# A change to a kernel

A Trainium2 kernel in raw Bass. Each change is traced through the code before it is run; then its result is given, and at the end why.

## The inputs

From the reference program:

~~~python
D_MODEL = 1024
BATCH = 1
SEQ = 256
DEPTH = 2
CHUNK = 64
N_META = 16
Q_BLOCK = 128
EPS = 1e-6
ROPE_THETA = 10000.0
RET_HEADS = 4
RET_QK_DIM = 128
RET_V_DIM = 128
RET_QK_W = RET_HEADS * RET_QK_DIM
RET_WIDTH = RET_HEADS * RET_V_DIM
MLA_HEADS = 4
MLA_NOPE = 128
MLA_ROPE = 64
MLA_V = 128
MLA_Q_RANK = 256
MLA_KV_RANK = 128
MLA_WIDTH = MLA_HEADS * MLA_V
MIX_WIDTH = RET_WIDTH + MLA_WIDTH
IN_SIZES = (RET_QK_W, RET_QK_W, RET_WIDTH, RET_WIDTH, MLA_Q_RANK, MLA_KV_RANK, MLA_ROPE)
D_IN = sum(IN_SIZES)
IN_SPLITS = tuple(int(s) for s in np.cumsum(IN_SIZES)[:-1])
D_FF = 3584
N_EXPERTS = 8
TOP_K = 2
N_DENSE = (DEPTH + 1) // 2
N_MOE = DEPTH // 2
kernel_name = "hybrid_retention_mla_moe_chunk_causal"
_drawn_inputs = setup_inputs
def setup_inputs(seed: int = 0) -> dict:
    key = jax.random.key(seed)
    ks = jax.random.split(key, 24)
    f32 = jnp.float32
    def nrm(k, shape, fan_in):
        return jax.random.normal(k, shape, f32) * (fan_in ** -0.5)
    def gain(k, shape):
        return 1.0 + 0.02 * jax.random.normal(k, shape, f32)
    return {
        "x": jax.random.normal(ks[0], (BATCH, SEQ, D_MODEL), f32),
        "meta_tokens": jax.random.normal(ks[1], (N_META, D_MODEL), f32),
        "attn_norm": gain(ks[2], (DEPTH, D_MODEL)),
        "w_in": nrm(ks[3], (DEPTH, D_MODEL, D_IN), D_MODEL),
        "q_norm": gain(ks[4], (DEPTH, MLA_Q_RANK)),
        "w_uq": nrm(ks[5], (DEPTH, MLA_Q_RANK, MLA_HEADS * (MLA_NOPE + MLA_ROPE)), MLA_Q_RANK),
        "kv_norm": gain(ks[6], (DEPTH, MLA_KV_RANK)),
        "w_ukv": nrm(ks[7], (DEPTH, MLA_KV_RANK, MLA_HEADS * (MLA_NOPE + MLA_V)), MLA_KV_RANK),
        "ret_out_gain": gain(ks[8], (DEPTH, RET_WIDTH)),
        "mla_out_gain": gain(ks[9], (DEPTH, MLA_WIDTH)),
        "w_out": nrm(ks[10], (DEPTH, MIX_WIDTH, D_MODEL), MIX_WIDTH),
        "ffn_norm": gain(ks[11], (DEPTH, D_MODEL)),
        "dense_w_gate": nrm(ks[12], (N_DENSE, D_MODEL, D_FF), D_MODEL),
        "dense_w_up": nrm(ks[13], (N_DENSE, D_MODEL, D_FF), D_MODEL),
        "dense_w_down": nrm(ks[14], (N_DENSE, D_FF, D_MODEL), D_FF),
        "router_w": nrm(ks[15], (N_MOE, D_MODEL, N_EXPERTS), D_MODEL),
        "moe_w_gate": nrm(ks[16], (N_MOE, N_EXPERTS, D_MODEL, D_FF), D_MODEL),
        "moe_w_up": nrm(ks[17], (N_MOE, N_EXPERTS, D_MODEL, D_FF), D_MODEL),
        "moe_w_down": nrm(ks[18], (N_MOE, N_EXPERTS, D_FF, D_MODEL), D_FF),
        "final_norm": gain(ks[19], (D_MODEL,)),
    }
def setup_inputs(seed=0):
    import zlib
    import numpy as np
    out = dict(_drawn_inputs(seed))
    spreads = {}
    factors = {'ret_out_gain': 4.641, 'final_norm': 8.163, 'q_norm': 3.572, 'ffn_norm': 3.396}
    for name, (base, spread) in spreads.items():
        noise = np.random.default_rng([zlib.crc32(name.encode()), seed]).standard_normal(out[name].shape)
        drawn = base * np.exp(spread * noise) if base else spread * noise
        out[name] = __import__('jax').numpy.asarray(drawn.astype(out[name].dtype))
    for name, factor in factors.items():
        out[name] = (out[name] * factor).astype(out[name].dtype)
    return out
~~~

## The kernel

This version passes the check below. Parts that the changes do not touch are left out, as marked.

~~~python
from contextlib import ExitStack
import numpy as np
import concourse.bass as bass
from concourse import mybir
F32 = mybir.dt.float32
F32R = mybir.dt.float32r
I32 = mybir.dt.int32
ALU = mybir.AluOpType
ACT = mybir.ActivationFunctionType
AX = mybir.AxisListType
P = 128
D = 1024
DK = D // P
META = 16
FRAMES = 256
L = META + FRAMES
CHUNK = 64
EPS = 1e-6
HEADS = 4
QR, KVR = 256, 128
ROPE = 64
SCALE = (P + ROPE) ** -0.5
DFF = 3584
EXPERTS = 8
CAP = 128
BIG = 1e30
SCRATCH = 13632
GAIN_AT = 10144
UNIT = 2048
SLOTS = 6
HSLOTS = 3
MOE_SLOTS = SLOTS + 1
AHEAD = HSLOTS - 1
UQ_COLS, UKV_COLS = 1536, 1024
DECAY, MASK = 384, 416
T1_COLS, T2_COLS = HEADS * DECAY + MASK, HEADS * L
ATTN_UNITS = 18
CHUNKS = DFF // 256
FFN_UNITS = 3 * CHUNKS
DENSE_AT = ATTN_UNITS
ATTN1_AT = ATTN_UNITS + FFN_UNITS
MOE_AT = 2 * ATTN_UNITS + FFN_UNITS
N_UNITS = MOE_AT + EXPERTS * FFN_UNITS
MOE_CHUNKS = DFF // 512
ROUNDS = FRAMES // CAP
PASSES = ROUNDS * EXPERTS
SLOT_COLS = PASSES + 1
U_UQ, U_UKV, U_RV, U_RG, U_T1, U_T2, U_WO = 6, 7, 8, 10, 12, 13, 14
G_ATTN, G_FFN, G_RET, G_MLA, G_Q, G_KV, G_COLS = 0, 16, 32, 40, 48, 52, 54
C_COS, C_SIN, C_COS64, C_SIN64 = 0, L, 2 * L, 3 * L
C_ID = 4 * L
C_TRI, C_IOTA = C_ID + P, C_ID + 2 * P
C_LOW = C_IOTA + CAP
C_PACK = C_LOW + EXPERTS * EXPERTS
C_ROW = C_PACK + 7 * P // 4
C_COLS = C_ROW + HEADS * P
TILES = [(META, P), (META + P, P), (0, META)]
OUTS = (["ckv", "kpe", "cq0", "cq1", "q0", "sckv", "scq", "q1", "q2", "q3", "k0", "k1", "k2", "k3",
         "qn0", "qn1", "qpe0", "qn2", "qpe1", "qn3", "kn0", "kn1", "kn2", "kn3", "v0", "v1", "v2",
         "rT0", "rT1", "rT2", "rT3", "rv0", "rv1", "rv2", "g0", "yM0", "g1", "yM1", "g2", "yM2", "yM3", "yR0", "sM", "yR1", "yR2", "bM0", "bM1", "bM2", "bM3",
         "yR3", "g3", "sR", "bR0", "bR1", "bR2", "bR3"])
N_OUTS = len(OUTS)
GROUPS = [(0, 4), (4, 6), (6, 7), (7, 8)]
ROPES = ["kpe", "q0", "q1", "q2", "q3", "k0", "k1", "k2", "k3", "qpe0", "qpe1"]
N_ROPES = len(ROPES)
DIRECT = (U_UQ, U_UKV, U_T1, U_T2)
def ffn_order():
    order = [("g", 0), ("u", 0)]
    for c in range(1, CHUNKS):
        order += [("g", c), ("u", c), ("d", c - 1)]
    return order + [("d", CHUNKS - 1)]
def moe_order():
    order = [(kind, 0, i) for kind in "gu" for i in range(2)]
    for c in range(1, MOE_CHUNKS):
        order += [(kind, c, i) for kind in "gu" for i in range(2)] + [("d", c - 1, i) for i in range(2)]
    return order + [("d", MOE_CHUNKS - 1, i) for i in range(2)]
FFN_ORDER = ffn_order()
FFN_POS = {key: n for n, key in enumerate(FFN_ORDER)}
MOE_ORDER = moe_order()
def is_direct(n):
    return (n - (ATTN1_AT if n >= ATTN1_AT else 0)) in DIRECT
SPLIT_OF = {}
DIRECT_OF = {}
for _n in range(MOE_AT):
    _t = DIRECT_OF if is_direct(_n) else SPLIT_OF
    _t[_n] = len(_t)
MOE_SPLIT = len(SPLIT_OF)
UNIT_OF = {v: k for k, v in SPLIT_OF.items()} | {MOE_SPLIT + n: MOE_AT + n for n in range(AHEAD)}
def build(nc, stream, h0, gains, router_w, fnorm, consts, out):
    with ExitStack() as ctx:
        def sb(name, shape, dt=F32):
            return ctx.enter_context(nc.sbuf_tensor(name, shape, dt))
        def sem(name):
            return ctx.enter_context(nc.semaphore(name))
        ring = sb("ring", [P, SLOTS, UNIT])
        w_hi = sb("w_hi", [P, HSLOTS, UNIT], F32R)
        w_lo = sb("w_lo", [P, HSLOTS, UNIT], F32R)
        hT = sb("hT", [P, DK, L])
# ... lines 99 to 102 left out
        half_a, half_b, half_c = [
            [parts[:, a:a + 4 * L].rearrange("p (k t) -> p k t", k=4) for a in (at, at + 4 * L)] for at in (0, 8 * L, 16 * L)]
        ad = parts[:, 16 * L:24 * L].rearrange("p (b f t) -> p b f t", b=4, f=2)
        ad_hi, ad_lo = [ad[:, 0], ad[:, 1]], [ad[:, 2], ad[:, 3]]
# ... lines 107 to 128 left out
        hn_rows = nc.dram_tensor("hn_rows", (FRAMES, D), F32).ap()
        acc_rows = nc.dram_tensor("acc_rows", (FRAMES + CAP, D), F32).ap()
        slot_rows = nc.dram_tensor("slot_rows", (P * SLOT_COLS, 2), I32).ap()
        at = [0]
        def carve(n):
            a = scratch[:, at[0]:at[0] + n]
            at[0] += n
            assert at[0] <= SCRATCH, at[0]
            return a
        def carve3(a, b):
            return carve(a * b).rearrange("p (a b) -> p a b", a=a)
        qT, kT, rg = carve3(HEADS, L), carve3(HEADS, L), carve3(HEADS, L)
        qn, kn = carve3(HEADS, L), carve3(HEADS, L)
        rv, vm = carve3(3, 512), carve3(3, 512)
        qpe, kpe, ckv, cq = carve3(2, L), carve(L), carve(L), carve3(2, L)
        raw = carve3(3, L)
        turned = rg[:, 0:3, :]
        rot = carve(L)
        std = carve3(HEADS, L)
        STx, STy = carve3(2, DECAY), carve3(2, L)
        at[0] = 0
        a_dense, sil_dense = carve3(2, L), carve3(2, L)
        at[0] = 0
        acc = carve3(2, D)
        hn_tok = carve3(2, D)
        sil_moe, a_moe = carve(512), carve(512)
        ye = carve(D)
        G = carve3(2, CAP)
        GWT = carve(FRAMES)
# ... lines 158 to 168 left out
        dev_tok = carve3(2, 4)
        assert at[0] <= GAIN_AT
        gain_row = scratch[:, GAIN_AT:GAIN_AT + D]
        x_rows = scratch[:, GAIN_AT + D:GAIN_AT + 2 * D]
# ... lines 173 to 177 left out
        bank = [ctx.enter_context(nc.psum_tensor(f"bank{i}", [P, 512], F32)) for i in range(8)]
# ... lines 179 to 218 left out
        def col(c, n=P):
            return c_sb[:, c:c + n]
        ident, tri = col(C_ID), col(C_TRI)
        def gain(c):
            return g_sb[:, c:c + 1]
        def slot(unit):
            return ring[:, unit % SLOTS, :]
        def moe_slot(m):
            s = m % MOE_SLOTS
            return ring[:, s, :] if s < SLOTS else hT[:, :, :].rearrange("p k t -> p (k t)")[:, 0:UNIT]
        def moe_arrivals(m):
            s = m % MOE_SLOTS
            return 16 * ((MOE_AT // SLOTS if s < SLOTS else 0) + m // MOE_SLOTS + 1)
        def arrived(eng, unit):
            eng.wait_ge(slot_in[unit % SLOTS], 16 * (unit // SLOTS + 1))
        def split(eng, unit):
            n = SPLIT_OF[unit]
            eng.wait_ge(split_lo, n + 1)
            return w_hi[:, n % HSLOTS, :], w_lo[:, n % HSLOTS, :]
        def base_of(layer):
            return 0 if layer == 0 else ATTN1_AT
        def o_(name, layer):
            return layer * N_OUTS + OUTS.index(name)
        def norm_bank(n):
            return bank[(7, 4, 7)[n]]
        def row(n, k):
            h = rows_in_halves[n][k // 4]
            return h[0][:, k % 4, :], h[1][:, k % 4, :]
        def row_gain(n, k):
            return gain((G_ATTN if n % 2 == 0 else G_FFN) + DK * (n // 2) + k)
        def p_of(h):
            return sq[:, h * 2 * L:h * 2 * L + MASK + META]
        used_cols = {U_UQ: UQ_COLS, U_UKV: UKV_COLS, U_T1: T1_COLS, U_T2: T2_COLS}
        block = ctx.enter_context(nc.Block())
        @block.sync
        def _(sp):
            def load(n, cols=UNIT):
                if n >= SLOTS:
                    old = n - SLOTS
                    if is_direct(old):
                        sp.wait_ge(direct_used, DIRECT_OF[old] + 1)
                    else:
                        sp.wait_ge(split_lo, SPLIT_OF[old] + 1)
                sp.dma_start(ring[:, n % SLOTS, 0:cols], stream[n, :, 0:cols]).then_inc(slot_in[n % SLOTS], 16)
            sp.dma_start(g_sb[:, :], gains).then_inc(gains_in, 16)
            def load_rows(q):
                sp.dma_start(hT[:, 2 * q:2 * q + 2, :], h0[:, 2 * q:2 * q + 2, :]).then_inc(x_in[q], 16)
            def load_half(j):
                c = slice(j * UNIT // 2, (j + 1) * UNIT // 2)
                sp.dma_start(ring[:, 0, c], stream[0, :, c]).then_inc(slot_in[0] if j else first_in, 16)
# ... lines 269 to 278 left out
            for n in range(3, MOE_AT):
                b = n - ATTN1_AT if n >= ATTN1_AT else n
                load(n, used_cols.get(b, UNIT) if b < ATTN_UNITS else UNIT)
                if n == ATTN1_AT + U_T2:
                    sp.wait_ge(rope_done, 2 * N_ROPES)
                    sp.dma_start(gain_row, fnorm[:, 1, :]).then_inc(gain_in, 16)
            def load_round(r):
                with sp.Fori(0, EXPERTS) as e:
                    it = r * EXPERTS + e
                    for m in range(FFN_UNITS):
                        if m == SLOTS:
                            sp.wait_ge(tok_free, 4)
                        before = SLOTS if 2 <= m < SLOTS else MOE_SLOTS
                        sp.wait_ge(split_lo, it * FFN_UNITS + (MOE_SPLIT + m - before + 1))
                        sp.dma_start(moe_slot(m), stream[e * FFN_UNITS + (MOE_AT + m), :, :]).then_inc(slot_in[m % MOE_SLOTS], 16)
# ... lines 294 to 350 left out
            def rows_of(n):
                pool.indirect_dma_start(
                    out=x_rows, out_offset=None, in_=hn_rows,
                    in_offset=bass.IndirectOffsetOnAxis(ap=slot_sb[:, n, 0:1], axis=0),
                    bounds_check=FRAMES - 1, oob_is_err=False).then_inc(rows_in, 16)
            def add_rows(n):
                pool.indirect_dma_start(
                    out=acc_rows, out_offset=bass.IndirectOffsetOnAxis(ap=slot_sb[:, n, 0:1], axis=0),
                    in_=ye, in_offset=None, compute_op=ALU.add).then_inc(acc_out, 16)
            def passes(first):
                for n in range(first, first + EXPERTS):
                    pool.wait_ge(gt_done, 2 * n + 2)
                    rows_of(n + 1)
                    if n:
                        pool.wait_ge(ye_ready, n + 1)
                        add_rows(n - 1)
            def take_back(count):
                pool.wait_ge(acc_out, 32 + 16 * (count - 1))
                pool.dma_start(acc[:, :, :], acc_rows[0:FRAMES, :].rearrange("(t p) d -> p t d", t=2)).then_inc(acc_in, 16)
# ... lines 370 to 378 left out
        def _(pe):
            used_up = []
            def release(i, inc):
                if inc is not None:
                    i.then_inc(inc, 1)
                elif used_up:
                    i.then_inc(*used_up.pop(0))
                return i
            def mm(dst, lhsT, rhs, start, stop, inc=None):
                return release(nc.tensor.matmul(dst, lhsT, rhs, start=start, stop=stop), inc)
            def turn(dst, src, inc=None):
                n = src.shape[0]
                return release(nc.tensor.transpose(dst, src, ident[0:n, 0:n]), inc)
            def mm3(dst, sta, mov, start, stop, inc=None):
                mm(dst, sta[0], mov[0], start, False)
                mm(dst, sta[1], mov[0], False, False)
                mm(dst, sta[0], mov[1], False, stop, inc)
            def keep_clock(count, b=6):
                for _ in range(count):
                    mm(bank[b][:, 0:P], ones, ones, True, True)
            def square_sum(n):
                pe.wait_ge(sq_summed, n + 1)
                mm(norm_bank(n)[:, 0:L], ones, sq3[:, 3, :], True, True, ms_done)
            def attention(layer):
                u0 = base_of(layer)
                def rot_bank(name, cols=L):
                    o = o_(name, layer)
                    if o >= 4:
                        pe.wait_ge(out_free, o - 3)
                    return bank[o % 4][:, 0:cols]
                def proj(name, unit, half):
                    dst = rot_bank(name)
                    w = [x.rearrange("p (k c) -> p k c", k=DK)[:, :, half * P:(half + 1) * P] for x in split(pe, u0 + unit)]
                    for k in range(DK):
                        mm3(dst, [x[:, k, :] for x in w], row(2 * layer, k), k == 0, k == DK - 1,
                            out_done if k == DK - 1 else None)
                    if half:
                        used_up.append((w_used, 1))
# ... lines 417 to 431 left out
                def ones_sum(name, srcs):
                    dst = rot_bank(name)
                    for i, x in enumerate(srcs):
                        mm(dst, ones, x, i == 0, i == len(srcs) - 1, out_done if i == len(srcs) - 1 else None)
                def up_q(name):
                    tile = int(name[-1]) + (2 if name[1] == "n" else 0)
                    dst = rot_bank(name)
                    if name == "qn0":
                        arrived(pe, u0 + U_UQ)
                        pe.wait_ge(c_ready, 3 * layer + 3)
                    w = slot(u0 + U_UQ)[:, 0:UQ_COLS].rearrange("p (k c) -> p k c", k=2)
                    for k in range(2):
                        mm(dst, w[:, k, tile * P:(tile + 1) * P], cq[:, k, :], k == 0, k == 1, out_done if k else None)
                def tok_rows(src, t):
                    p0, n = TILES[t]
                    return src[:, p0:p0 + n]
# ... lines 448 to 470 left out
                def prob_transposes(h):
                    x, y = pair(h)
                    pe.wait_ge(p2_ready, HEADS * layer + h + 1)
                    p = p_of(h)
                    a, b, m = p[:, 0:META + P], p[:, META + P:MASK], p[0:META, MASK:MASK + META]
                    turn(x[:, 0:P], a[:, META:META + P])
                    turn(x[:, P:2 * P], b[:, META:META + P])
                    turn(x[:, 2 * P:3 * P], b[:, META + P:L])
                    turn(y[0:META, 0:META], m)
                    turn(y[0:META, META:META + P], a[:, 0:META])
                    turn(y[0:META, META + P:L], b[:, 0:META], pt_done)
                def retention_scores(h):
                    x, y = pair(HEADS + h)
                    mm(x[:, 0:2 * P], kT[:, h, META:META + P], qT[:, h, META:L], True, True)
                    mm(x[:, 2 * P:3 * P], kT[:, h, META + P:L], qT[:, h, META + P:L], True, True)
                    mm(y[0:META, 0:L], kT[:, h, 0:META], qT[:, h, :], True, True, rs_done)
                def weigh(name, u, vals):
                    h = u % HEADS
                    dst = rot_bank(name)
                    if u < HEADS:
                        pe.wait_ge(pt_free, HEADS * layer + h + 1)
                    else:
                        pe.wait_ge(decayed, HEADS * layer + h + 1)
                    if u == 0:
                        pe.wait_ge(out_free, o_("rv2", layer) + 1)
                    if u == 2 * HEADS - 1:
                        used_up.append((direct_used, 2))
                    c = slice(h * P, (h + 1) * P)
                    b = u % 2
                    mm(dst, vals[0:META, 2, c], STy[0:META, b, :], True, False)
                    mm(dst[:, META:L], vals[:, 0, c], STx[:, b, 0:2 * P], False, False)
                    mm(dst[:, META + P:L], vals[:, 1, c], STx[:, b, 2 * P:3 * P], False, True, out_done)
                def pack_sum(name, odd):
                    dst = rot_bank(name)
                    pe.wait_ge(out_free, o_("yR3" if odd else "yM3", layer) + 1)
                    for h in range(HEADS):
                        mm(dst, col(C_PACK + 96 - 32 * h), sq3[:, 2 * h + odd, :], h == 0, h == HEADS - 1,
                           out_done if h == HEADS - 1 else None)
                def spread(name):
                    odd, h = name[1] == "R", int(name[2])
                    dst = rot_bank(name)
                    pe.wait_ge(pack_ready, 2 * layer + odd + 1)
                    q = slice(32 * h, 32 * h + 32)
                    mm(dst, col(C_ROW + h * P)[q, :], sq3[q, 2 * odd, :], True, True, out_done)
                proj_first(("ckv", "kpe"))
                proj("cq0", 1, 0)
                square_sum(2 * layer)
                pe.wait_ge(const_in, 16)
                proj("cq1", 1, 1)
                proj("q0", 2, 0)
                pe.wait_ge(out_free, o_("cq1", layer) + 1)
                ones_sum("sckv", [sq3[:, 0, :]])
                ones_sum("scq", [sq3[:, 1, :], sq3[:, 2, :]])
                for r, name in enumerate(ROPES[2:9], start=1):
                    proj(name, 2 + r // 2, r % 2)
                for name in OUTS[OUTS.index("qn0"):OUTS.index("kn0")]:
                    up_q(name)
                used_up.append((direct_used, 1))
                arrived(pe, u0 + U_UKV)
                w = slot(u0 + U_UKV)
                for h in range(HEADS):
                    mm(rot_bank(f"kn{h}"), w[:, h * P:(h + 1) * P], ckv, True, True, out_done)
                for t in range(3):
                    dst = rot_bank(f"v{t}", 512)[0:TILES[t][1], :]
                    mm(dst, tok_rows(ckv, t), w[:, 512:1024], True, True, out_done)
                used_up.append((direct_used, 1))
                latent_scores(0)
                latent_scores(1)
                for h in range(HEADS):
                    proj(f"rT{h}", U_RV + h // 2, h % 2)
                    if h in (1, 2):
                        latent_scores(1 + h)
                prob_transposes(0)
                for t in range(3):
                    p0, rows = TILES[t]
                    dst = rot_bank(f"rv{t}", 512)
                    pe.wait_ge(out_free, o_("rT3", layer) + 1)
                    for h in range(HEADS):
                        turn(dst[0:rows, h * P:(h + 1) * P], std[:, h, p0:p0 + rows], out_done if h == HEADS - 1 else None)
                proj("g0", U_RG, 0)
                prob_transposes(1)
                weigh("yM0", 0, vm)
                proj("g1", U_RG, 1)
                prob_transposes(2)
                weigh("yM1", 1, vm)
                proj("g2", U_RG + 1, 0)
                prob_transposes(3)
                weigh("yM2", 2, vm)
                retention_scores(0)
                weigh("yM3", 3, vm)
                retention_scores(1)
                weigh("yR0", 4, rv)
                pack_sum("sM", 0)
                retention_scores(2)
                weigh("yR1", 5, rv)
                retention_scores(3)
                weigh("yR2", 6, rv)
                spread("bM0")
                spread("bM1")
                spread("bM2")
                spread("bM3")
                weigh("yR3", 7, rv)
                proj("g3", U_RG + 1, 1)
                pack_sum("sR", 1)
                def wo(d, heads, last):
                    w = [x.rearrange("p (k c) -> p k c", k=DK)[:, :, (d % 2) * P:(d % 2 + 1) * P]
                         for x in split(pe, u0 + U_WO + d // 2)]
                    for k in heads:
                        if d == 0 and k < HEADS:
                            pe.wait_ge(mix_ready, 5 * layer + 2 + k)
                        m = [x[:, k % 4, p0:L] for x in (ret_parts if k < HEADS else mla_parts)[layer]]
                        inc = wo_done if last and k == 3 else mla_read if (d, k) == (DK - 1, DK - 1) else None
                        mm3(bank[(d + 4) % 8][:, p0:L], [x[:, k, :] for x in w], m, k == 4, last and k == 3, inc)
                    if last and d % 2:
                        used_up.append((w_used, 1))
                p0 = 0 if layer == 0 else META
                latent, retained = range(4, 8), range(4)
                pe.wait_ge(decayed, HEADS * (layer + 1))
                pe.wait_ge(mix_ready, 5 * layer + 1)
                for d in range(3):
                    wo(d, latent, False)
                for h in range(HEADS):
                    spread(f"bR{h}")
                wo(3, latent, False)
                pe.wait_ge(out_free, (layer + 1) * N_OUTS)
                wo(4, latent, False)
                wo(5, latent, False)
                for d in range(6):
                    wo(d, retained, True)
                if layer == 0:
                    wo(6, latent, False)
                    wo(7, latent, False)
                    wo(6, retained, True)
                    wo(7, retained, True)
                else:
                    wo(6, [*latent, *retained], True)
                    tokens(0)
                    wo(7, [*latent, *retained], True)
                    tokens(1)
            def tokens(part):
                added = 8 + DK * CHUNKS
                k0, k1 = (0, 6) if part == 0 else (6, 8)
                if part == 0:
                    pe.wait_ge(rw_ready, 1)
                for k in range(k0, k1):
                    pe.wait_ge(h_added, added + k + 1)
                    if k == 0:
                        pe.wait_ge(h_added, added + 6)
                    for t in range(2):
                        p0 = TILES[t][0]
                        mm(bank[t][:, 0:EXPERTS], hT[:, k, p0:p0 + P], rw_gain[:, k, :],
                           k == 0, k == DK - 1, lg_done if t == 1 and k == DK - 1 else None)
                for t in range(2):
# ... lines 624 to 664 left out
            def routing():
                pe.wait_ge(sel_ready, 1)
                pe.wait_ge(h_added, 16 + DK * CHUNKS)
                b = bank[2]
                mm(b[:, 0:8], tri, sel[:, 0, :], True, True)
                mm(b[:, 8:16], ones, sel[:, 0, :], True, False)
                mm(b[:, 8:16], tri, sel[:, 1, :], False, True)
                mm(b[:, 16:24], ones, sel[:, 0, :], True, False)
                mm(b[:, 16:24], ones, sel[:, 1, :], False, True, pos_done)
            def gather_first():
                pe.wait_ge(tok_free, 4)
                pe.wait_ge(g_ready, 1)
                for d in range(DK):
                    if d % 4 == 0:
                        pe.wait_ge(tokhn_ready, 2 * (d // 4) + 2)
                    for t in range(2):
                        mm(bank[7 - d // 4][:, (d % 4) * CAP:(d % 4 + 1) * CAP], hn_tok[:, t, d * P:(d + 1) * P],
                           G[:, t, :], t == 0, t == 1, gt_done if d % 4 == 3 and t == 1 else None)
            def turn_rows(it):
                pe.wait_ge(rows_in, it * 16 + 16)
                for d in range(DK):
                    turn(bank[7 - d // 4][:, (d % 4) * CAP:(d % 4 + 1) * CAP], x_rows[:, d * P:(d + 1) * P],
                         gt_done if d % 4 == 3 else None)
# ... lines 688 to 698 left out
                def ready(key):
                    m = MOE_SPLIT + MOE_ORDER.index(key)
                    pe.wait_ge(split_lo, it * FFN_UNITS + (m + 1))
                    return w_hi[:, m % HSLOTS, :], w_lo[:, m % HSLOTS, :]
# ... lines 703 to 712 left out
                def turn_hidden(c):
                    pe.wait_ge(e_af, it * MOE_CHUNKS + c + 1)
                    for f in range(4):
                        turn(bank[6 if c < MOE_CHUNKS - 1 else 3][:, f * CAP:(f + 1) * CAP], a_moe[:, f * P:(f + 1) * P],
                             at_done if f == 3 else None)
# ... lines 718 to 759 left out
        def _(act):
            A = nc.scalar.activation
            def high(n):
                arrived(act, UNIT_OF[n])
                if n >= HSLOTS:
                    act.wait_ge(w_used, n - HSLOTS + 1)
                A(w_hi[:, n % HSLOTS, :], slot(UNIT_OF[n]), ACT.Copy).then_inc(split_hi, 1)
            def high_half(j):
                act.wait_ge(slot_in[0] if j else first_in, 16)
                c = slice(j * UNIT // 2, (j + 1) * UNIT // 2)
                A(w_hi[:, 0, c], ring[:, 0, c], ACT.Copy).then_inc(split_hi if j else first_hi, 1)
            def row_high(n, k):
                if n:
                    act.wait_ge(h_added, [0, 0, 8 + DK * (CHUNKS - 1)][n] + k + 1)
                elif k % 2 == 0:
                    act.wait_ge(x_in[k // 2], 16)
                if n == 1 and k == 4:
                    act.wait_ge(mla_read, 1)
                A(row(n, k)[0], hT[:, k, :], ACT.Copy, scale=row_gain(n, k)).then_inc(row_hi, 1)
            def row_square(k):
                A(sq3[:, k, :], hT[:, k, :], ACT.Square).then_inc(sq_ready, 1)
            def row_root(n):
                act.wait_ge(ms_done, n + 1)
                A(std[:, 3, :], norm_bank(n)[:, 0:L], ACT.Sqrt, bias=eps_sb[:, 0:1], scale=1.0 / D).then_inc(std_ready, 1)
# ... lines 784 to 798 left out
            def attention(layer):
                def src(name, rows=P, cols=L):
                    o = o_(name, layer)
                    act.wait_ge(out_done, o + 1)
                    return bank[o % 4][0:rows, 0:cols]
                b = SPLIT_OF[base_of(layer)]
                def keep(name, dst, rows=P, cols=L):
                    A(dst, src(name, rows, cols), ACT.Copy).then_inc(out_free, 1)
                def keep_square(name, dst, sq_dst):
                    s = src(name)
                    A(dst, s, ACT.Copy)
                    A(sq_dst, s, ACT.Square).then_inc(out_free, 1)
                def mean(name, dst, n):
                    A(dst, src(name), ACT.Copy, scale=1.0 / n).then_inc(out_free, 1)
                def root(name, dst, n):
                    A(dst, src(name), ACT.Sqrt, bias=eps_sb[:, 0:1], scale=1.0 / n).then_inc(out_free, 1)
# ... lines 815 to 825 left out
                def exps(h):
                    act.wait_ge(p1_ready, HEADS * layer + h + 1)
                    p = p_of(h)
                    for t, (rows, c0, c1) in enumerate([(P, 0, META + P), (P, META + P, MASK), (META, MASK, MASK + META)]):
                        x = A(p[0:rows, c0:c1], p[0:rows, c0:c1], ACT.Exp, bias=nmx[0:rows, h, t:t + 1], scale=SCALE,
                              accum_out=sums[0:rows, h, t:t + 1])
                    x.then_inc(exp_done, 1)
                def tables(h):
                    act.wait_ge(pt_done, HEADS * layer + h + 1)
                    x, y = bank[4 + 2 * (h % 2)], bank[5 + 2 * (h % 2)]
                    A(STx[:, h % 2, :], x[:, 0:3 * P], ACT.Copy)
                    A(STy[0:META, h % 2, :], y[0:META, 0:L], ACT.Copy).then_inc(pt_free, 1)
# ... lines 838 to 876 left out
                for name in OUTS[OUTS.index("g0"):]:
                    h = int(name[-1]) if name[-1].isdigit() else 0
                    if name[0] == "g":
                        keep(name, rg[:, h, :])
                        if h == 0:
                            tables(0)
# ... lines 883 to 900 left out
                    elif name == "sR":
                        high(b + 12)
                        act.wait_ge(rg_scaled, 2 * layer + 2)
                        A(rg[:, :, :], rg[:, :, :], ACT.Silu).then_inc(silu_g, 1)
                for h in range(HEADS):
                    act.wait_ge(mixf_ready, 5 * layer + 2 + h)
# ... lines 907 to 919 left out
                def copy(n):
                    part, t = n // 2, n % 2
                    A(acc[:, t, part * 512:(part + 1) * 512], bank[4 + n][:, :], ACT.Copy).then_inc(tok_free, 1)
                def square(n):
                    part, t = n // 2, n % 2
                    act.wait_ge(tok_done, n + 1)
                    A(sq[:, n * 512:(n + 1) * 512], bank[4 + n][:, :], ACT.Square,
                      accum_out=dev_tok[:, t, part:part + 1]).then_inc(tok_square, 1)
# ... lines 928 to 937 left out
            def scatter_copy(it):
                act.wait_ge(w_used, it * FFN_UNITS + MOE_SPLIT)
                act.wait_ge(acc_out, it * 16 + 16)
                A(ye[:, 0:512], bank[4][:, :], ACT.Copy, scale=slot_gate[:, it, :])
                A(ye[:, 512:1024], bank[5][:, :], ACT.Copy, scale=slot_gate[:, it, :]).then_inc(ye_ready, 1)
            def take(n):
                for j in range(2):
                    act.wait_ge(gt_done, n * 2 + j + 1)
                    A(x_hi[:, 4 * j:4 * j + 4, :], bank[7 - j][:, :].rearrange("p (a b) -> p a b", a=4), ACT.Copy).then_inc(e_xhi, 1)
            def expert(it):
                def high_of(m):
                    n = MOE_SPLIT + m
                    act.wait_ge(slot_in[m % MOE_SLOTS], it * (16 * FFN_UNITS // MOE_SLOTS) + moe_arrivals(m))
                    act.wait_ge(w_used, it * FFN_UNITS + (n - HSLOTS + 1))
                    A(w_hi[:, n % HSLOTS, :], moe_slot(m), ACT.Copy).then_inc(split_hi, 1)
                def hidden(c):
                    act.wait_ge(at_done, it * MOE_CHUNKS + c + 1)
                    A(ae_hi[c % 2], bank[6 if c < MOE_CHUNKS - 1 else 3][:, :], ACT.Copy).then_inc(e_ahi, 1)
# ... lines 956 to 1013 left out
        def _(dve):
            V = nc.vector
            chain = [0]
            def link(ins, inc=None):
                if inc is not None:
                    ins.then_inc(inc, 1)
                    dve.wait_ge(inc, 1)
                    return
                chain[0] += 1
                ins.then_inc(link_sem, 1)
                dve.wait_ge(link_sem, chain[0])
            def low(n):
                dve.wait_ge(split_hi, n + 1)
                V.tensor_tensor(w_lo[:, n % HSLOTS, :], slot(UNIT_OF[n]), w_hi[:, n % HSLOTS, :].bitcast(F32),
                                ALU.subtract).then_inc(split_lo, 1)
            def low_half(j):
                dve.wait_ge(split_hi if j else first_hi, 1)
                c = slice(j * UNIT // 2, (j + 1) * UNIT // 2)
                V.tensor_tensor(w_lo[:, 0, c], ring[:, 0, c], w_hi[:, 0, c].bitcast(F32),
                                ALU.subtract).then_inc(split_lo if j else first_lo, 1)
            def row_low(n, k):
                dve.wait_ge(row_hi, n * DK + k + 1)
                high_part, low_part = row(n, k)
                V.scalar_tensor_tensor(out=low_part, in0=hT[:, k, :], scalar=row_gain(n, k), in1=high_part.bitcast(F32),
                                       op0=ALU.mult, op1=ALU.subtract).then_inc(row_ready, 1)
            def sum_squares(n):
                dve.wait_ge(sq_ready, n * DK + DK)
                link(V.tensor_tensor(sq3[:, 0:4, :], sq3[:, 0:4, :], sq3[:, 4:8, :], ALU.add))
                link(V.tensor_tensor(sq3[:, 2:4, :], sq3[:, 0:2, :], sq3[:, 2:4, :], ALU.add))
                V.tensor_tensor(sq3[:, 3, :], sq3[:, 2, :], sq3[:, 3, :], ALU.add).then_inc(sq_summed, 1)
            def row_scale(n):
                dve.wait_ge(std_ready, n + 1)
                link(V.reciprocal(r_row[:, :], std[:, 3, :]))
            def attention(layer):
                u0 = base_of(layer)
                b = SPLIT_OF[u0]
                def rope(r):
                    name = ROPES[r]
                    if name == "kpe":
                        dst = kpe
                    elif name.startswith("qpe"):
                        dst = qpe[:, int(name[3]), :]
                    else:
                        dst = (qT if name[0] == "q" else kT)[:, int(name[1]), :]
                    cos, sin = (col(C_COS64, L), col(C_SIN64, L)) if "pe" in name else (cos_r[:, :], sin_r[:, :])
                    dve.wait_ge(out_free, o_(name, layer) + 1)
                    V.tensor_tensor(dst, raw[:, r % 3, :], cos, ALU.mult).then_inc(link_sem, 1)
                    chain[0] += 1
                    if layer or r:
                        dve.wait_ge(rope_done, layer * N_ROPES + r)
                    V.tensor_tensor(rot, turned[:, r % 3, :], sin, ALU.mult).then_inc(rot_ready, 1)
                    dve.wait_ge(link_sem, chain[0])
                    dve.wait_ge(rot_ready, layer * N_ROPES + r + 1)
                    if name == "kpe":
                        link(V.tensor_tensor(dst, dst, rot, ALU.add))
                        V.tensor_tensor(dst, dst, r_row[:, :], ALU.mult).then_inc(rope_done, 1)
                    else:
                        V.tensor_tensor(dst, dst, rot, ALU.add).then_inc(rope_done, 1)
                def latent_norm():
                    dve.wait_ge(mean_rooted, layer + 1)
                    link(V.reciprocal(std[:, 0:2, :], std[:, 0:2, :]))
                    for x, g, s in [(ckv, G_KV + layer, 0), (cq[:, 0, :], G_Q + 2 * layer, 1), (cq[:, 1, :], G_Q + 2 * layer + 1, 1)]:
                        V.scalar_tensor_tensor(out=x, in0=x, scalar=gain(g), in1=std[:, s, :],
                                               op0=ALU.mult, op1=ALU.mult).then_inc(c_ready, 1)
                def mask_max(h):
                    dve.wait_ge(sc_done, HEADS * layer + h + 1)
                    ps, p = bank[6 + h % 2], p_of(h)
                    mask = slot(u0 + U_T1)[:, HEADS * DECAY:HEADS * DECAY + MASK]
                    link(V.tensor_tensor(p[:, 0:MASK], ps[:, 0:MASK], mask, ALU.add))
                    V.tensor_copy(p[0:META, MASK:MASK + META], ps[0:META, MASK:MASK + META]).then_inc(sc_free, 1)
                    dve.wait_ge(sc_free, HEADS * layer + h + 1)
                    for t, (rows, c0, c1) in enumerate([(P, 0, META + P), (P, META + P, MASK), (META, MASK, MASK + META)]):
                        link(V.tensor_reduce(nmx[0:rows, h, t:t + 1], p[0:rows, c0:c1], axis=AX.X, op=ALU.max))
                    V.tensor_scalar(nmx[:, h, :], nmx[:, h, :], -SCALE, None, ALU.mult).then_inc(p1_ready, 1)
                def normalise(h):
                    dve.wait_ge(exp_done, HEADS * layer + h + 1)
                    link(V.reciprocal(sums[:, h, :], sums[:, h, :]))
                    p = p_of(h)
                    for t, (rows, c0, c1) in enumerate([(P, 0, META + P), (P, META + P, MASK), (META, MASK, MASK + META)]):
                        x = V.tensor_scalar(p[0:rows, c0:c1], p[0:rows, c0:c1], sums[0:rows, h, t:t + 1], None, ALU.mult)
                    x.then_inc(p2_ready, 1)
                def decay(h):
                    dve.wait_ge(rs_done, HEADS * layer + h + 1)
                    s = h % 2
                    t1, t2 = slot(u0 + U_T1), slot(u0 + U_T2)
                    V.tensor_tensor(STx[:, s, :], bank[4 + 2 * s][:, 0:3 * P], t1[:, h * DECAY:(h + 1) * DECAY], ALU.mult)
                    V.tensor_tensor(STy[0:META, s, :], bank[5 + 2 * s][0:META, 0:L], t2[0:META, h * L:(h + 1) * L],
                                    ALU.mult).then_inc(decayed, 1)
                def rest(j):
                    dve.wait_ge(mix_hi, 5 * layer + j + 1)
                    if j == 0:
                        (high_part, dst), full = mla_parts[layer], qn[:, :, :]
                    else:
                        (high_part, dst), full = [x[:, j - 1, :] for x in ret_parts[layer]], qT[:, j - 1, :]
                    V.tensor_tensor(dst, full, high_part.bitcast(F32), ALU.subtract).then_inc(mix_ready, 1)
                dve.wait_ge(const_in, 16)
                row_scale(2 * layer)
                V.tensor_tensor(cos_r[:, :], col(C_COS, L), r_row[:, :], ALU.mult)
                link(V.tensor_tensor(sin_r[:, :], col(C_SIN, L), r_row[:, :], ALU.mult))
                rope(0)
                low(b + 3)
                low(b + 4)
                rope(1)
                dve.wait_ge(eps_ready, layer + 1)
                dve.wait_ge(out_free, o_("scq", layer) + 1)
                V.tensor_tensor(std[:, 0:2, :], std[:, 0:2, :], std[:, 2:3, :].to_broadcast([P, 2, L]), ALU.add).then_inc(mean_ready, 1)
                low(b + 5)
                latent_norm()
                rope(2)
                rope(3)
                low(b + 6)
                rope(4)
                V.tensor_tensor(cos_r[:, :], cos_r[:, :], r_row[:, :], ALU.mult)
                link(V.tensor_tensor(sin_r[:, :], sin_r[:, :], r_row[:, :], ALU.mult))
                rope(5)
                low(b + 7)
                rope(6)
                rope(7)
                for r in range(8, N_ROPES):
                    rope(r)
                low(b + 8)
                dve.wait_ge(ones_set, 4)
                arrived(dve, u0 + U_T1)
                for h in range(HEADS - 1):
                    mask_max(h)
                normalise(0)
                mask_max(HEADS - 1)
                for h in range(1, HEADS):
                    normalise(h)
                low(b + 9)
                low(b + 10)
                low(b + 11)
                arrived(dve, u0 + U_T2)
                decay(0)
                decay(1)
                dve.wait_ge(out_free, o_("sM", layer) + 1)
                V.reciprocal(sq3[:, 0, :], sq3[:, 0, :]).then_inc(pack_ready, 1)
                decay(2)
                decay(3)
                dve.wait_ge(out_free, o_("g2", layer) + 1)
                V.tensor_tensor(rg[:, 0:3, :], rg[:, 0:3, :], r_row[:, :].unsqueeze(1).to_broadcast([P, 3, L]),
                                ALU.mult).then_inc(rg_scaled, 1)
                for h in range(HEADS):
                    m = qn[:, h, :]
                    dve.wait_ge(out_free, o_(f"bM{h}", layer) + 1)
                    x = V.scalar_tensor_tensor(out=m, in0=m, scalar=gain(G_MLA + 4 * layer + h), in1=std[:, h, :],
                                               op0=ALU.mult, op1=ALU.mult)
                x.then_inc(mixf_ready, 1)
                rest(0)
                dve.wait_ge(out_free, o_("g3", layer) + 1)
                V.tensor_tensor(rg[:, 3, :], rg[:, 3, :], r_row[:, :], ALU.mult).then_inc(rg_scaled, 1)
                dve.wait_ge(out_free, o_("sR", layer) + 1)
                V.reciprocal(sq3[:, 2, :], sq3[:, 2, :]).then_inc(pack_ready, 1)
                low(b + 12)
                dve.wait_ge(silu_g, layer + 1)
                for h in range(HEADS):
                    m = qT[:, h, :]
                    x = V.scalar_tensor_tensor(out=m, in0=m, scalar=gain(G_RET + 4 * layer + h), in1=rg[:, h, :],
                                               op0=ALU.mult, op1=ALU.mult)
                link(x)
                for h in range(HEADS):
                    dve.wait_ge(out_free, o_(f"bR{h}", layer) + 1)
                    V.tensor_tensor(qT[:, h, :], qT[:, h, :], std[:, h, :], ALU.mult).then_inc(mixf_ready, 1)
                    if h:
                        rest(h)
                rest(HEADS)
                p0 = 0 if layer == 0 else META
                for d in range(DK):
                    if layer == 0 and d == 6:
                        row_low(1, 3)
                        row_low(1, 4)
                    dve.wait_ge(wo_done, DK * layer + d + 1)
                    V.tensor_tensor(hT[:, d, p0:L], hT[:, d, p0:L], bank[(d + 4) % 8][:, p0:L], ALU.add).then_inc(h_added, 1)
                    if layer == 0 and 2 <= d < 5:
                        row_low(1, d - 2)
                    elif layer == 0 and d == 6:
                        row_low(1, 5)
                    if d in (2, 4) or (d == 6 and layer == 1):
                        low(b + 12 + d // 2)
                if layer == 0:
                    row_low(1, 6)
                    row_low(1, 7)
                    low(b + 15)
                    sum_squares(1)
            def dense():
                def add(c, ds):
                    for d in ds:
                        dve.wait_ge(d_done, c * DK + d + 1)
                        if d == 0:
                            dve.wait_ge(h_added, 8 + c * DK)
                        V.tensor_tensor(hT[:, d, :], hT[:, d, :], bank[4 + d % 4][:, 0:L], ALU.add).then_inc(h_added, 1)
                for m, (kind, c) in enumerate(FFN_ORDER):
# ... lines 1206 to 1224 left out
                    if m < FFN_UNITS - 2:
                        low(n)
                for d in range(DK):
                    add(CHUNKS - 1, (d,))
# ... lines 1229 to 1231 left out
            def routing():
                E = EXPERTS
# ... lines 1234 to 1238 left out
                lb = logit.unsqueeze(3).to_broadcast([P, 2, E, E])
                low = col(C_LOW, E * E).rearrange("p (a b) -> p a b", a=E).unsqueeze(1).to_broadcast([P, 2, E, E])
                ca, cb = [x.rearrange("p (t a) b -> p t a b", t=2) for x in (cmp_a, cmp_b)]
                V.tensor_tensor(ca, la, lb, ALU.is_gt)
                link(V.tensor_tensor(cb, la, lb, ALU.is_equal))
                link(V.tensor_tensor(cb, cb, low, ALU.mult))
                link(V.tensor_tensor(ca, ca, cb, ALU.add))
                link(V.tensor_reduce(rank, ca, axis=AX.X, op=ALU.add))
# ... lines 1247 to 1292 left out
            def take(n):
                for j in range(2):
                    dve.wait_ge(e_xhi, n * 2 + j + 1)
                    d = slice(4 * j, 4 * j + 4)
                    x = V.tensor_tensor(x_lo[:, d, :], bank[7 - j][:, :].rearrange("p (a b) -> p a b", a=4),
                                        x_hi[:, d, :].bitcast(F32), ALU.subtract)
                x.then_inc(xg_ready, 1)
            def add_out(j):
                dve.wait_ge(sc_out, j + 1)
                t, half = j // 2, j % 2
                a = acc[:, t, half * 512:(half + 1) * 512]
                V.tensor_tensor(a, a, bank[j][:, :], ALU.add).then_inc(acc_added, 1)
            def expert(it):
                def low_of(m):
                    n = MOE_SPLIT + m
                    dve.wait_ge(split_hi, it * FFN_UNITS + (n + 1))
                    V.tensor_tensor(w_lo[:, n % HSLOTS, :], moe_slot(m), w_hi[:, n % HSLOTS, :].bitcast(F32),
                                    ALU.subtract).then_inc(split_lo, 1)
                def hidden(c):
                    dve.wait_ge(e_ahi, it * MOE_CHUNKS + c + 1)
                    V.tensor_tensor(ae_lo[c % 2], bank[6 if c < MOE_CHUNKS - 1 else 3][:, :], ae_hi[c % 2].bitcast(F32),
                                    ALU.subtract).then_inc(e_a, 1)
# ... lines 1315 to 1330 left out
            for k in range(DK):
                if k == 4:
                    low_half(1)
                row_low(0, k)
            low(1)
            sum_squares(0)
            low(2)
            attention(0)
            row_scale(1)
            low(SPLIT_OF[DENSE_AT] + 2)
            dense()
            low(SPLIT_OF[ATTN1_AT] + 1)
            sum_squares(2)
            low(SPLIT_OF[ATTN1_AT] + 2)
            attention(1)
            routing()
# ... lines 1347 to 1368 left out
def _tables():
    f = np.float32
    pos = np.arange(L, dtype=f)
    def angles(dim):
        inv = f(10000.0) ** (-np.arange(0, dim, 2, dtype=f) / f(dim))
        ang = (pos[:, None] * inv[None, :]).astype(f)
        return np.cos(ang).astype(f).T, np.sin(ang).astype(f).T
    c = np.zeros((P, C_COLS), f)
    cos, sin = angles(P)
    c[:, C_COS:C_COS + L], c[:, C_SIN:C_SIN + L] = np.tile(cos, (2, 1)), np.concatenate([-sin, sin])
    cos, sin = angles(ROPE)
    c[:, C_COS64:C_COS64 + L], c[:, C_SIN64:C_SIN64 + L] = np.tile(cos, (4, 1)), np.tile(np.concatenate([-sin, sin]), (2, 1))
    c[:, C_ID:C_ID + P] = np.eye(P)
    c[:, C_TRI:C_TRI + P] = np.triu(np.ones((P, P)), 1)
    c[:, C_IOTA:C_IOTA + CAP] = np.arange(CAP)
    c[:, C_LOW:C_PACK] = np.tril(np.ones((EXPERTS, EXPERTS)), -1).ravel()
    c[:, C_PACK + 96:C_PACK + P] = 1.0
    for h in range(HEADS):
        c[32 * h, C_ROW + h * P:C_ROW + (h + 1) * P] = 1.0
    gamma = np.log1p(-np.exp2(-5.0 - np.arange(HEADS, dtype=np.float64)))
    t1, t2 = np.zeros((P, T1_COLS), f), np.zeros((P, T2_COLS), f)
    j = np.arange(P)
    i = np.arange(2 * P)
    allowed = i[None, :] // CHUNK >= j[:, None] // CHUNK
    for h in range(HEADS):
        w = np.exp(gamma[h] * np.abs(i[None, :] - j[:, None])) * allowed * P ** -0.5
        t1[:, h * DECAY:h * DECAY + 2 * P] = w
        t1[:, h * DECAY + 2 * P:(h + 1) * DECAY] = w[:, :P]
        a = np.arange(L)
        t2[:META, h * L:(h + 1) * L] = np.exp(gamma[h] * np.abs(a[None, :] - np.arange(META)[:, None])) * P ** -0.5
    block = np.where(j[:, None] // CHUNK >= j[None, :] // CHUNK, 0.0, -BIG)
    m = t1[:, HEADS * DECAY:]
    m[:, META:META + P] = block
    m[:, META + P + META + P:] = block
    return c, t1, t2
def kernel(**inputs):
    import numpy as _np
    import concourse.bacc as _bacc
    from concourse import mybir as _mybir
    from concourse.bass_utils import run_bass_kernel_spmd as _run
    x = {k: _np.asarray(v) for k, v in inputs.items()}
    consts, t1, t2 = _tables()
    units = _np.zeros((N_UNITS, P, UNIT), _np.float32)
    def cols(w):
        return w.reshape(DK, P, 256).transpose(1, 0, 2).reshape(P, UNIT)
    for layer in range(2):
        at = 0 if layer == 0 else ATTN1_AT
        rq, rk, rv, rg, cq, ckv, kr = _np.split(x["w_in"][layer], [512, 1024, 1536, 2048, 2304, 2432], axis=1)
        units[at] = cols(_np.concatenate([ckv, kr, kr], axis=1))
        units[at + 1] = cols(cq)
        for i in range(2):
            units[at + 2 + i] = cols(rq[:, 256 * i:256 * (i + 1)])
            units[at + 4 + i] = cols(rk[:, 256 * i:256 * (i + 1)])
            units[at + U_RV + i] = cols(rv[:, 256 * i:256 * (i + 1)])
            units[at + U_RG + i] = cols(rg[:, 256 * i:256 * (i + 1)])
        uq = x["w_uq"][layer].reshape(QR, HEADS, P + ROPE)
        uq = _np.concatenate([uq[:, :, P:].reshape(QR, HEADS * ROPE), uq[:, :, :P].reshape(QR, HEADS * P)], axis=1)
        units[at + U_UQ, :, :UQ_COLS] = uq.reshape(2, P, 768).transpose(1, 0, 2).reshape(P, UQ_COLS)
        ukv = x["w_ukv"][layer].reshape(KVR, HEADS, 2, P).transpose(0, 2, 1, 3)
        units[at + U_UKV, :, :UKV_COLS] = ukv.reshape(KVR, UKV_COLS)
        units[at + U_T1, :, :T1_COLS], units[at + U_T2, :, :T2_COLS] = t1, t2
        for i in range(4):
            units[at + U_WO + i] = cols(x["w_out"][layer][:, 256 * i:256 * (i + 1)])
    def ffn(at, gate, up, down):
        for n, (kind, c) in enumerate(FFN_ORDER):
            if kind == "d":
                units[at + n] = down[256 * c:256 * (c + 1)].reshape(2, P, D).transpose(1, 0, 2).reshape(P, UNIT)
            else:
                units[at + n] = cols((gate if kind == "g" else up)[:, 256 * c:256 * (c + 1)])
    ffn(DENSE_AT, x["dense_w_gate"][0], x["dense_w_up"][0], x["dense_w_down"][0])
    for e in range(EXPERTS):
        for n, (kind, c, i) in enumerate(MOE_ORDER):
            if kind == "d":
                w = x["moe_w_down"][0, e][512 * c + 256 * i:512 * c + 256 * (i + 1)].reshape(2, P, D)
            else:
                w = x["moe_w_gate" if kind == "g" else "moe_w_up"][0, e][512 * i:512 * (i + 1), 512 * c:512 * (c + 1)].reshape(4, P, 512)
            units[MOE_AT + e * FFN_UNITS + n] = w.transpose(1, 0, 2).reshape(P, UNIT)
    def lanes(v):
        return v.reshape(-1, P).T
    gains = _np.concatenate([lanes(x[n]) for n in ("attn_norm", "ffn_norm", "ret_out_gain", "mla_out_gain", "q_norm", "kv_norm")], axis=1)
    h0 = _np.concatenate([x["meta_tokens"], x["x"][0]], axis=0).T.reshape(DK, P, L).transpose(1, 0, 2)
    arrays = {
        "stream": units, "h0": h0, "gains": gains,
        "router_w": x["router_w"][0].reshape(DK, P, EXPERTS).transpose(1, 0, 2),
        "fnorm": _np.broadcast_to(_np.stack([x["final_norm"], x["ffn_norm"][1]]), (P, 2, D)), "consts": consts,
    }
    arrays = {k: _np.ascontiguousarray(v) for k, v in arrays.items()}
    nc = _bacc.Bacc("TRN2", target_bir_lowering=False, num_devices=1)
    args = [nc.dram_tensor(k, v.shape, _mybir.dt.float32, kind="ExternalInput").ap() for k, v in arrays.items()]
    args.append(nc.dram_tensor("out", (FRAMES, D), _mybir.dt.float32, kind="ExternalOutput").ap())
    build(nc, *args)
    r = _run(nc, [arrays], core_ids=[0])
    return _np.asarray(r.results[0]["out"]).reshape(1, FRAMES, D)
~~~

## The check

Each version is built for the chip and then run in the instruction-level simulator with its race detector on. The run must end, and the outputs must be finite and agree with the reference within bounds. A version can fail by a data race, a semaphore race, a deadlock, NaN or inf, wrong values, a read of memory that it has not written, or a refusal by the build. The simulator fills memory that was never written with NaN and refuses most reads of bytes that still belong to an earlier tile.

## Change 1, to the kernel above

~~~diff
--- before.py
+++ after.py
@@ -45,7 +45,7 @@
 ROUNDS = FRAMES // CAP
 PASSES = ROUNDS * EXPERTS
 SLOT_COLS = PASSES + 1
-U_UQ, U_UKV, U_RV, U_RG, U_T1, U_T2, U_WO = 6, 7, 8, 10, 12, 13, 14
+U_UQ, U_UKV, U_RV, U_RG, U_T1, U_RG2, U_T2, U_WO = 6, 7, 8, 10, 11, 12, 13, 14
 G_ATTN, G_FFN, G_RET, G_MLA, G_Q, G_KV, G_COLS = 0, 16, 32, 40, 48, 52, 54
 C_COS, C_SIN, C_COS64, C_SIN64 = 0, L, 2 * L, 3 * L
 C_ID = 4 * L
@@ -553,7 +553,7 @@
                 proj("g1", U_RG, 1)
                 prob_transposes(2)
                 weigh("yM1", 1, vm)
-                proj("g2", U_RG + 1, 0)
+                proj("g2", U_RG2, 0)
                 prob_transposes(3)
                 weigh("yM2", 2, vm)
                 retention_scores(0)
@@ -570,7 +570,7 @@
                 spread("bM2")
                 spread("bM3")
                 weigh("yR3", 7, rv)
-                proj("g3", U_RG + 1, 1)
+                proj("g3", U_RG2, 1)
                 pack_sum("sR", 1)
                 def wo(d, heads, last):
                     w = [x.rearrange("p (k c) -> p k c", k=DK)[:, :, (d % 2) * P:(d % 2 + 1) * P]
@@ -1131,11 +1131,12 @@
                 rope(7)
                 for r in range(8, N_ROPES):
                     rope(r)
-                low(b + 8)
                 dve.wait_ge(ones_set, 4)
                 arrived(dve, u0 + U_T1)
                 for h in range(HEADS - 1):
                     mask_max(h)
+                    if h == 1:
+                        low(b + 8)
                 normalise(0)
                 mask_max(HEADS - 1)
                 for h in range(1, HEADS):
@@ -1420,7 +1421,7 @@
             units[at + 2 + i] = cols(rq[:, 256 * i:256 * (i + 1)])
             units[at + 4 + i] = cols(rk[:, 256 * i:256 * (i + 1)])
             units[at + U_RV + i] = cols(rv[:, 256 * i:256 * (i + 1)])
-            units[at + U_RG + i] = cols(rg[:, 256 * i:256 * (i + 1)])
+            units[at + (U_RG, U_RG2)[i]] = cols(rg[:, 256 * i:256 * (i + 1)])
         uq = x["w_uq"][layer].reshape(QR, HEADS, P + ROPE)
         uq = _np.concatenate([uq[:, :, P:].reshape(QR, HEADS * ROPE), uq[:, :, :P].reshape(QR, HEADS * P)], axis=1)
         units[at + U_UQ, :, :UQ_COLS] = uq.reshape(2, P, 768).transpose(1, 0, 2).reshape(P, UQ_COLS)
~~~

### Trace

1. The hunks in order.
 - Constants: `U_T1` goes from 12 to 11 and a new `U_RG2 = 12` appears. `DIRECT` becomes (6, 7, 11, 13), and `SPLIT_OF`/`DIRECT_OF` follow.
 - `proj("g2", ...)`: reads unit 12 instead of 11.
 - `proj("g3", ...)`: the same.
 - DVE: `low(b + 8)` moves from before `arrived(dve, u0 + U_T1)` to after `mask_max(1)`.
 - Host: the second `rg` half is packed into unit 12; T1 goes to 11 by name.

2. Index maps. Layer 0 direct: 6→0, 7→1, 11→2, 13→3. Split: 0..5→0..5, 8→6, 9→7, 10→8, 12→9, 14..17→10..13. Counts are unchanged: `MOE_SPLIT` is 78 - 8 = 70, and layer 1 has b = 56. Thus `low(b + 9)` converts unit 12, and `split(pe, u0 + 12)` waits `split_lo >= b+10`, using slot (b+9) % 3. Producer and consumer agree.

3. Host contents. `units[at + (U_RG, U_RG2)[i]]` fills 10 and 12; `U_RV + i` fills 8 and 9; T1 fills 11, T2 13 and `U_WO` 14..17. No collision. `used_cols` is keyed by `U_T1`, so unit 11 loads 1952 columns and unit 12 all 2048. The mask slice ends at 1536 + 416 = 1952, inside what is loaded.

4. Is T1's slot overwritten early? Unit 11 sits in slot 5; the next tenant is unit 17. `load(17)` has old = 11 and waits `direct_used >= 3`. The count goes 1, 2, then by 2 from `used_up.append((direct_used, 2))` in `weigh("yR3", 7, rv)`. That is popped by a matmul after `pe.wait_ge(decayed, HEADS * layer + h + 1)` with h = 3, so every `decay` has read T1, and the mask was read earlier. The slot is closed.

5. Is RG2's slot overwritten early? Unit 12 is in slot 0; `load(18)` waits `split_lo >= 10`, which `low(b + 9)` raises. Loading unit 12 itself displaces unit 6 after `direct_used >= 1`; loading 11 displaces unit 5 after `split_lo >= 6`. Both match the readers.

6. Could the later unit 17 deadlock? SP now stops at 17 until yR3. Units 14, 15 and 16, displacing 8, 9 and 10, are loaded before it, on `split_lo` 7, 8 and 9. Unit 17 is split b+13, first needed by `low(b + 13)` at d == 2 and `wo(6, ...)`, both after yR3. Its `high` call is in left-out lines; it also waits `w_used >= b+11`, met only after split b+10 is used, by `wo(1, ...)`, again past yR3. No cycle.

7. Could unit 12 arrive too late for `high(b + 9)`? That call waits `w_used >= b+7`, released after rT1. `used_up` is FIFO, so both earlier `direct_used` entries precede it. SP can then load 12.

8. The moved `low(b + 8)`: `mask_max(0)` and `(1)` need `sc_done` from `latent_scores(0)` and `(1)`, issued before any rT projection. `proj` of rT0..rT3 needs splits b+6 and b+7 only, already converted. Unit 10 is first needed at g0. `high(b + 8)` on ACT cannot depend on `p1_ready`, since formerly `low(b + 8)` preceded `mask_max(0)`. `load(16)` merely waits longer. The latent_scores body is left out, but it precedes g0 on PE.

9. MoE handover: slot 0 at `load_round(0)`, m = 0, previously held T1, and now holds unit 72, split 65, needing `split_lo >= 66`. The line gives only 70 + 0 - 7 + 1 = 64. Is this a race? SP has already passed `load(77)`, old = 71, which now waits `direct_used >= 7`. PE raises that at layer 1's yR3, after `proj("g2", U_RG2, 0)` waited for `split_lo >= 66`. The chain DVE→PE→SP orders the read before the DMA. For m = 1, slot 1 holds T2: the step of 2 means 7 implies 8, after `decayed`. For m = 2 the wait is 67, unit 74's conversion. Closed.

10. Semaphore counts: every slot still gets 13 stream loads before MoE, so `moe_arrivals` holds. `arrived` for unit 11 asks 32 on `slot_in[5]`; unit 17's increment follows the reads (step 4). `split_lo` is still raised in index order. The `gain_in` trigger at 73 is unchanged.

11. Forecast: a pass. The riskiest new access is the m = 0 MoE load over RG2's slot, closed by `sp.wait_ge(direct_used, DIRECT_OF[old] + 1)` for unit 77. Left-out ACT lines leave a small remainder.

Verdict before the run: it passes the check (chance of passing: 91 in 100).

### Result

The version passed the check. It also gave the right result on a Trainium2 chip.

## Why change 1 passed

A near version deadlocked:

~~~text
DeadlockException: Deadlock detected!
simulate(): machine quiescent with 31 timeline(s) still parked — deadlock:
  Core 0: SP waits for PE, PE waits for ACT, ACT waits for SP.
  The program has branches, so an instruction said to be still to come may never run.
  Core 0: SP is stuck at I-83 (DMACopy, kernel.py:262): direct_used (Sem107) is 2 and must be >= 3. PE I-1961 (Matmult, kernel.py:388) would add 2, but comes 45 instructions after I-1902, where PE is stuck; 3 more instructions would add to it.
  Core 0: PE is stuck at I-1902 (Matmult, kernel.py:388): pt_free (Sem161) is 2 and m
~~~

From that version to this one:

~~~diff
--- before.py
+++ after.py
@@ -46,5 +46,5 @@
 PASSES = ROUNDS * EXPERTS
 SLOT_COLS = PASSES + 1
-U_UQ, U_UKV, U_T1, U_RV, U_RG, U_T2, U_WO = 6, 7, 8, 9, 11, 13, 14
+U_UQ, U_UKV, U_RV, U_RG, U_T1, U_RG2, U_T2, U_WO = 6, 7, 8, 10, 11, 12, 13, 14
 G_ATTN, G_FFN, G_RET, G_MLA, G_Q, G_KV, G_COLS = 0, 16, 32, 40, 48, 52, 54
 C_COS, C_SIN, C_COS64, C_SIN64 = 0, L, 2 * L, 3 * L
@@ -554,5 +554,5 @@
                 prob_transposes(2)
                 weigh("yM1", 1, vm)
-                proj("g2", U_RG + 1, 0)
+                proj("g2", U_RG2, 0)
                 prob_transposes(3)
                 weigh("yM2", 2, vm)
@@ -571,5 +571,5 @@
                 spread("bM3")
                 weigh("yR3", 7, rv)
-                proj("g3", U_RG + 1, 1)
+                proj("g3", U_RG2, 1)
                 pack_sum("sR", 1)
                 def wo(d, heads, last):
@@ -1422,5 +1422,5 @@
             units[at + 4 + i] = cols(rk[:, 256 * i:256 * (i + 1)])
             units[at + U_RV + i] = cols(rv[:, 256 * i:256 * (i + 1)])
-            units[at + U_RG + i] = cols(rg[:, 256 * i:256 * (i + 1)])
+            units[at + (U_RG, U_RG2)[i]] = cols(rg[:, 256 * i:256 * (i + 1)])
         uq = x["w_uq"][layer].reshape(QR, HEADS, P + ROPE)
         uq = _np.concatenate([uq[:, :, P:].reshape(QR, HEADS * ROPE), uq[:, :, :P].reshape(QR, HEADS * P)], axis=1)
~~~

The order of units in the stream could most easily have broken. SP issues loads in order, and `load(n)` over a direct slot stops on `sp.wait_ge(direct_used, DIRECT_OF[old] + 1)`. For T1 that value is 3, reached only by the step of 2 released in `weigh("yR3", 7, rv)`, after all decays.

In the near version T1 was unit 8, in slot 2. Unit 14 takes that slot, so SP stopped before `w_out` began. The message shows this: SP has `direct_used` at 2 and needs 3; PE would add 2 at I-1961, but is stuck at I-1902 on `pt_free`, raised by ACT's `tables`; ACT waits for SP. Likely ACT sat in the `high` of unit 14; its place is left out. DVE's `low(b + 10)`, ahead of `decay(0)`, needs the same unit.

`U_T1, U_RG2, U_T2, U_WO = 11, 12, 13, 14` puts T1 in slot 5, whose next tenant is unit 17. Units 14 and 15, needed by `low(b + 10)` and `low(b + 11)` before the decays, and unit 16 load first. Unit 17 is split b+13, first lowered at `d == 2`, after yR3. The rule comes from the code; the message confirms the cycle.

The trace in hindsight. The forecast was right. Step 6 decided it: SP stops at unit 17 until yR3, and that unit's first reader comes after yR3. The near run is that suspicion come true for unit 14. The recount agrees: `load(17)` needs 3, `load(18)` needs 10, the MoE waits are 64, 65 and 67, and `direct_used` runs 1, 2, 4, 5, 6, 8. Step 6 rested partly on the left-out `high(b + 13)`, and step 8 inferred ACT's order from the earlier version without seeing the latent_scores body; the pass settles both doubts for this program. Step 6 did not spell out that `low(b + 10)` and `low(b + 11)` stand ahead of `decay(0)`.

To carry over. When units of an in-order load ring are renumbered, find the next tenant of each long-held slot and check that neither it nor any later load is needed before the holder's release.
